# A change to a kernel

A Trainium2 kernel in Tile. Each change is traced through the code before it is run; then its result is given, and at the end why.

## The inputs

From the reference program:

~~~python
D_MODEL = 1024
BATCH = 1
SEQ = 256
DEPTH = 2
N_MIXERS = 2
N_ATTN_LAYERS = (DEPTH + 1) // 2
N_SSM_LAYERS = DEPTH // 2
D_FF = 2816
ATTN_HEADS = 16
ATTN_HEAD_DIM = 64
KV_RANK = 256
IDX_HEADS = 8
IDX_HEAD_DIM = 64
TOPK_MAX = 256
Q_BLOCK = 128
ATTN_Q_DIM = ATTN_HEADS * ATTN_HEAD_DIM
ATTN_IN = ATTN_Q_DIM + KV_RANK + IDX_HEADS * IDX_HEAD_DIM + IDX_HEAD_DIM + IDX_HEADS
SSM_INNER = 2 * D_MODEL
SSM_HEAD_DIM = 64
SSM_HEADS = SSM_INNER // SSM_HEAD_DIM
SSM_GROUPS = 4
SSM_STATE = 128
SSM_CONV = 4
SSM_CHUNK = 128
SSM_CONV_DIM = SSM_INNER + 2 * SSM_GROUPS * SSM_STATE
SSM_IN = SSM_INNER + SSM_CONV_DIM + SSM_HEADS
DEEPNORM_ALPHA = (2.0 * DEPTH) ** 0.25
DEEPNORM_BETA = (8.0 * DEPTH) ** -0.25
LN_EPS = 1e-5
RMS_EPS = 1e-6
kernel_name = 'hybrid_dsa_ssd_macaron_deepnorm'
~~~

The reference program's inputs, by name, type and shape:

~~~text
x: float32 [1, 256, 1024]
ln_g: float32 [2, 3, 1024]
ln_b: float32 [2, 3, 1024]
ffn1_w_in: float32 [2, 1024, 5632]
ffn1_w_out: float32 [2, 2816, 1024]
ffn2_w_in: float32 [2, 1024, 5632]
ffn2_w_out: float32 [2, 2816, 1024]
attn_w_in: float32 [1, 1024, 1864]
attn_kv_norm: float32 [1, 256]
attn_w_uk: float32 [1, 16, 64, 256]
attn_w_uv: float32 [1, 16, 256, 64]
attn_w_out: float32 [1, 1024, 1024]
ssm_w_in: float32 [1, 1024, 5152]
ssm_conv_w: float32 [1, 4, 3072]
ssm_conv_b: float32 [1, 3072]
ssm_dt_bias: float32 [1, 32]
ssm_a_log: float32 [1, 32]
ssm_d: float32 [1, 32]
ssm_norm_g: float32 [1, 2048]
ssm_w_out: float32 [1, 2048, 1024]
~~~

## The kernel

This version passes the check below. Parts that the changes do not touch are left out, as marked.

~~~python
from contextlib import ExitStack
import numpy as np
import concourse.bass as bass
import concourse.tile as tile
from concourse import mybir
from concourse._compat import with_exitstack
from concourse.masks import make_identity
F32 = mybir.dt.float32
F32R = mybir.dt.float32r
AF = mybir.ActivationFunctionType
ALU = mybir.AluOpType
AX = mybir.AxisListType
D = 1024
SEQ = 256
DEPTH = 2
DK = D // 128
FF = 2816
NJ = FF // 128
HEADS = 16
HD = 64
KVR = 256
IH = 8
TOPK = 64
INNER = 2048
SH = 32
SG = 4
ALPHA = (2.0 * DEPTH) ** 0.25
LN_EPS = 1e-5
RMS_EPS = 1e-6
MASKED = -1e30
TAKEN = -3e38
OQ, OC, OQI, OKI, OWI = 0, 1024, 1280, 1792, 1856
OZ, OXS, OB, OCC, ODT = 0, 2048, 4096, 4608, 5120
NA_ATTN = KVR + IH + HD
class Plan:
    def __init__(self):
        self.raws, self.forms = [], []
    def raw(self, a):
        self.raws.append(a)
        return len(self.raws) - 1
    def append(self, a):
        self.forms.append((self.raw(a), None, False))
        return self.forms[-1][0]
    def sum(self, r, other, dma=False):
        self.forms.append((r, other, dma))
WIDE = 2
LAG = 6
SEVEN = (8, 12, 16)
MOST = 2500
def ffn_steps():
    steps, j, o = [], 2 * WIDE, 0
    while j < NJ:
        kind, n = ('S', 4) if j in SEVEN else ('R', 1)
        j += n
        outs = list(range(o, min(o + 4, max(o, j - LAG))))
        o += len(outs)
        steps.append((kind, j - n, outs))
    assert o == NJ - LAG, o
    return steps
def ffn_units(ws, wi, wo, wide, lag):
    def colblk(c0):
        return wi[:, c0:c0 + 128]
    def ktile(blk):
        n = blk.shape[1]
        return blk.reshape(DK, 128, n).transpose(1, 0, 2)
    def out_unit(j):
        ws.append(wo[j * 128:(j + 1) * 128])
    for w in range(wide):
        j = 2 * w
        blk = np.concatenate([wi[:, j * 128:(j + 2) * 128], wi[:, FF + j * 128:FF + (j + 2) * 128]], axis=1)
        t = ktile(blk)
        for k in range(0, DK, 2):
            ws.append(t[:, k:k + 2].reshape(128, -1))
    def quarter(j, kh):
        blk = np.concatenate([wi[:, j * 128:(j + 2) * 128], wi[:, FF + j * 128:FF + (j + 2) * 128]], axis=1)
        t = ktile(blk)
        return [t[:, k:k + 2].reshape(128, -1) for k in (4 * kh, 4 * kh + 2)]
    for kind, j, outs in ffn_steps():
        if kind == 'S':
            outs = outs + [None] * (4 - len(outs))
            def out():
                o = outs.pop(0)
                if o is not None:
                    out_unit(o)
            b11 = [ws.append(a) for a in quarter(j, 0)]
            b12 = [ws.raw(a) for a in quarter(j + 2, 0)]
            for i in range(2):
                ws.sum(b11[i], b12[i])
            out()
            b22 = [ws.append(a) for a in quarter(j + 2, 1)]
            for i in range(2):
                ws.sum(b11[i], b22[i])
            out()
            for i in range(2):
                ws.sum(b12[i], b22[i], True)
            b21 = [ws.append(a) for a in quarter(j, 1)]
            out()
            for i in range(2):
                ws.sum(b11[i], b21[i], True)
            out()
        else:
            ws.append(ktile(colblk(j * 128)).reshape(128, -1))
            ws.append(ktile(colblk(FF + j * 128)).reshape(128, -1))
            for o in outs:
                out_unit(o)
    for j in range(NJ - lag, NJ):
        out_unit(j)
def a_units(ws, blk, per):
    t = blk.reshape(DK, 128, -1).transpose(1, 0, 2)
    for k in range(0, DK, per):
        n = min(per, DK - k)
        ws.append(t[:, k:k + n].reshape(128, -1))
def b_units(ws, wi, c0, n):
    for c in range(c0, c0 + n * 128, 128):
        ws.append(wi[:, c:c + 128].reshape(DK, 128, 128).transpose(1, 0, 2).reshape(128, -1))
def attn_units(ws, wi, uk, uv, wo):
    blk = np.concatenate([wi[:, OC:OC + KVR], wi[:, OWI:OWI + IH], wi[:, OKI:OKI + HD]], axis=1)
# ... lines 118 to 122 left out
    for w in (ukt, uvt):
        for r in range(2):
            ws.append(w[r * 128:(r + 1) * 128])
    b_units(ws, wi, OQ + 512, 4)
    for k in range(8):
        ws.append(wo[k * 128:(k + 1) * 128])
def ssd_units(ws, wi, wo):
    def zcol(g):
        return wi[:, OZ + g * 512:OZ + (g + 1) * 512]
    def out(g, k0, k1):
        for k in range(4 * g + k0, 4 * g + k1):
            ws.append(wo[k * 128:(k + 1) * 128])
    def xs(g, i0, i1):
        b_units(ws, wi, OXS + g * 512 + i0 * 128, i1 - i0)
# ... lines 137 to 150 left out
WARM = 3
FILL = 2
def all_units(v):
    ws = Plan()
    ffn_units(ws, v['ffn1_w_in'][0], v['ffn1_w_out'][0], WIDE, LAG)
    attn_units(ws, v['attn_w_in'][0], v['attn_w_uk'][0], v['attn_w_uv'][0], v['attn_w_out'][0])
    ffn_units(ws, v['ffn2_w_in'][0], v['ffn2_w_out'][0], WIDE, LAG)
    ffn_units(ws, v['ffn1_w_in'][1], v['ffn1_w_out'][1], WIDE, LAG)
    ssd_units(ws, v['ssm_w_in'][0], v['ssm_w_out'][0])
    ffn_units(ws, v['ffn2_w_in'][1], v['ffn2_w_out'][1], WIDE, LAG)
    return ws
class Weights:
    def __init__(self, nc, raw_tile, split_pool, src, widths, forms, slots, raws):
        self.nc, self.raw_tile, self.sp, self.src = nc, raw_tile, split_pool, src
        self.widths, self.forms, self.slots, self.raws = widths, forms, slots, raws
        self.offs = np.concatenate([[0], np.cumsum(np.array(widths) * 128)]).tolist()
        self.n, self.nraw = len(forms), len(widths)
        self.loaded = self.summed = self.made = self.done = self.dead = self.debt = 0
        self.defer = False
# ... lines 170 to 176 left out
        for u, f in enumerate(forms):
            self.prior[u] = last.get(f[0], (-1, None))
            last[f[0]] = (u, u)
            if f[1] is not None:
                last[f[1]] = (last.get(f[1], (-1, None))[0], u)
            for r in f[:2]:
                if r is not None:
                    self.uses[r] = self.uses.get(r, 0) + 1
    def parts(self, u):
        w = self.widths[self.forms[u][0]]
        return [(0, w // 2), (w // 2, w // 2)] if u == 0 else [(0, w)]
    def load(self):
        r = self.loaded
        w = self.widths[r]
        t = self.raw_tile("raw")
        for c, n in self.parts(0) if r == 0 else [(0, w)]:
            self.nc.sync.dma_start(t[:, c:c + n], bass.AP(tensor=self.src.tensor, offset=self.offs[r] + c,
                                                          ap=[[w, 128], [1, n]]))
        self.raw[r] = t
        self.loaded += 1
    def used(self, r):
        self.uses[r] -= 1
        if not self.uses[r]:
            self.raw.pop(r)
            self.dead += 1
    def owe(self, cols):
        self.debt += cols
    def product(self):
        self.debt = max(self.debt - 2400, 0)
    def add(self, u):
        r, other, _ = self.forms[u]
        self.nc.gpsimd.dma_start(self.raw[r], self.raw[other], accum_op=ALU.add)
        self.used(other)
        self.added.add(u)
        self.adds.remove(u)
    def early(self):
        for u in self.adds[:8]:
            r, other, _ = self.forms[u]
            form, use = self.prior[u]
            if max(r, other) < self.loaded and max(form, -1) < self.made and form not in self.late \
                    and (use is None or use < self.summed):
                self.add(u)
    def sum(self):
        u = self.summed
        r, other, dma = self.forms[u]
        while self.loaded <= max(r, other or 0):
            self.load()
        if other is not None and u not in self.added:
            held = [i for i, v in enumerate(self.late) if self.forms[v][0] == r]
            if held:
                self.lows(len(self.late) - 1 - held[-1])
            if dma:
                self.add(u)
# ... lines 230 to 233 left out
        self.summed += 1
    def sums(self, ahead=2):
        self.early()
        while self.summed < min(self.n, self.made + ahead):
            u = self.summed
            form = self.prior[u][0]
            if self.forms[u][1] is not None and u not in self.added and (form >= self.made or form in self.late):
                return
            self.sum()
        self.early()
    def make(self, between=None):
# ... lines 245 to 250 left out
        h = self.sp.tile([128, 1024], F32R, name=f"wh{u}", tag="wh", bufs=self.slots)
        lo = self.sp.tile([128, 1024], F32R, name=f"wl{u}", tag="wl", bufs=self.slots)
        for c, n in self.parts(u):
            if u in self.scale:
                nc.scalar.activation(h[:, c:c + n], raw[:, c:c + n], AF.Copy, scale=self.scale[u])
            else:
                nc.scalar.copy(h[:, c:c + n], raw[:, c:c + n])
            if between:
                nc.vector.tensor_sub(lo[:, c:c + n], raw[:, c:c + n], h[:, c:c + n].bitcast(F32))
                if not c:
                    between()
        if u in self.by_dma:
            nc.scalar.activation(lo, raw, AF.Copy, scale=-1.0)
            nc.gpsimd.dma_start(lo.bitcast(F32), raw, accum_op=ALU.add)
        if between or u in self.by_dma:
            self.used(r)
        else:
            self.late.append(u)
        self.hl[u] = (h, lo)
        self.made += 1
        self.owe(w)
    def lows(self, keep=0):
        while len(self.late) > max(keep, 0):
            u = self.late.pop(0)
            h, lo = self.hl[u]
            r = self.forms[u][0]
# ... lines 277 to 286 left out
    def prefetch(self):
        while self.loaded < self.nraw and self.loaded < self.dead + self.raws:
            self.load()
    def highs(self, n=1):
        while n and self.made < self.n and self.made < self.done + self.slots:
            self.make()
            n -= 1
    def pump(self, n=1, now=False, most=None):
        now = now or not self.defer
        if not now:
            self.lows()
        while n and self.made < self.n and self.made < self.done + self.slots:
            if most is not None and self.debt > most and self.made > self.done + 5:
                break
            self.make()
            n -= 1
        if now:
            self.lows()
        else:
            self.sums()
    def get(self, u):
        while self.made <= u:
            assert self.made < self.done + self.slots, (u, self.done)
            self.make()
        if u in self.late:
            self.lows(len(self.late) - 1 - self.late.index(u))
        return self.hl[u]
    def retire(self, upto):
        for u in [u for u in self.hl if u < upto]:
            self.free(u)
    def free(self, u):
        self.hl.pop(u)
        self.done += 1
def head_banks(n, per, base=0):
    return [[base + b + p + 2 * i for i in range(per)] for b in range(0, n, 2 * per) for p in range(2)]
def bcast_rows(ap, off, n):
    return bass.AP(tensor=ap.tensor, offset=ap.offset + off, ap=[[0, 128], [1, n]])
@with_exitstack
def trunk_kernel(ctx: ExitStack, tc: tile.TileContext, widths, forms, x, ln_g, ln_b, wts, kvg, convp,
                 dt_bias, a_log, d_skip, norm_g, out):
    nc = tc.nc
    SLOTS, RAWS = 10, 4
    consts = ctx.enter_context(tc.tile_pool(name="consts", bufs=1))
    ring = ctx.enter_context(tc.tile_pool(name="ring", bufs=1))
    wk = ctx.enter_context(tc.tile_pool(name="wk", bufs=1))
    dram = ctx.enter_context(tc.tile_pool(name="dram", bufs=1, space=bass.MemoryType.DRAM))
    psum = ctx.enter_context(tc.tile_pool(name="psum", bufs=1, space=bass.MemoryType.PSUM))
    ctx.enter_context(tc.manual_schedule())
    cnt = [0]
    def nm(s):
        cnt[0] += 1
        return f"{s}_{cnt[0]}"
    def f4(s):
        return wk.tile([128, 1024], F32, name=nm(s), tag="f4", bufs=12)
    def f2(s):
        return wk.tile([128, 512], F32, name=nm(s), tag="f2", bufs=9)
    def f1(s):
        return wk.tile([128, 256], F32, name=nm(s), tag="f1", bufs=6)
    def r2(s):
        return wk.tile([128, 512], F32R, name=nm(s), tag="r2", bufs=10)
    def tiny(s, n=32):
        return wk.tile([128, n], F32, name=nm(s), tag=f"tiny{n}", bufs=14 if n == 32 else 4)
    def consts_w(s):
        return wk.tile([128, 64], F32, name=nm(s), tag="sp" + s, bufs=1)
    def pmm():
        return psum.tile([128, 512], F32, name=nm("pmm"), tag="pmm", bufs=2)
    spare = [0]
    def pspare(n):
        spare[0] = (spare[0] + 1) % (n + 2)
        if spare[0] < 2:
            return pmm()
        a, b = divmod(spare[0] - 2, 2)
        return psum.tile([128, 512], F32, name=nm("psp"), tag=f"acc{a}{b}", bufs=1)
    def ptr():
        return psum.tile([128, 512], F32, name=nm("ptr"), tag="ptr", bufs=2)
    W = Weights(nc, f4, ring, wts, widths, forms, SLOTS, RAWS)
    xs_ = [consts.tile([128, D], F32, name=f"x{t}") for t in range(2)]
    def load_x(eng, t, hf):
        c = slice(hf * 512, (hf + 1) * 512)
        eng.dma_start(xs_[t][:, c], x[0, t * 128:(t + 1) * 128, c])
# ... lines 367 to 374 left out
    half = consts.tile([128, 1], F32, name="half")
    nc.vector.memset(half, 0.5)
    nc.scalar.activation(half, half, AF.Silu)
    ident = consts.tile([128, 128], F32, name="ident")
    make_identity(nc, ident)
    warm = ptr()
    def warm_up(n):
        for i in range(n):
            nc.tensor.transpose(warm[:, (i % 4) * 128:(i % 4 + 1) * 128], ident, ident)
    warm_up(10)
    tri = consts.tile([128, 128], F32, name="tri")
# ... lines 386 to 388 left out
    after = consts.tile([128, 128], F32, name="after")
    nc.gpsimd.memset(after, 1.0)
    nc.gpsimd.affine_select(after, after, pattern=[[-1, 128]], compare_op=ALU.is_gt, fill=0.0,
                            base=0, channel_multiplier=1)
    cbias = consts.tile([128, 128], F32, name="cbias")
# ... lines 394 to 396 left out
    mhalf = consts.tile([128, 1], F32, name="mhalf")
    nc.gpsimd.memset(mhalf, -0.5)
    kvg_sb = consts.tile([128, 2], F32, name="kvg_sb")
    nc.gpsimd.dma_start(kvg_sb, kvg)
    convp_sb = consts.tile([128, 5, 24], F32, name="convp_sb")
    nc.gpsimd.dma_start(convp_sb, convp)
    dtb = consts.tile([128, SH], F32, name="dtb")
    nc.gpsimd.dma_start(dtb, bcast_rows(dt_bias, 0, SH))
    al = consts.tile([128, SH], F32, name="al")
    nc.gpsimd.dma_start(al, bcast_rows(a_log, 0, SH))
    ng_sb = consts.tile([128, 16], F32, name="ng_sb")
    nc.gpsimd.dma_start(ng_sb, norm_g)
    dsk = consts.tile([128, SH], F32, name="dsk")
    nc.gpsimd.dma_start(dsk, bcast_rows(d_skip, 0, SH))
    def rsqrt_pool(src, eps, scale=1.0):
        n = src.shape[1]
        e = tiny("rse")
        nc.gpsimd.tensor_scalar(e[:, :n], src, float(scale), float(eps), op0=ALU.mult, op1=ALU.add)
        o = tiny("rs")
        nc.gpsimd.tensor_tensor(o[:, :n], e[:, :n], mhalf.to_broadcast([128, n]) if n > 1 else mhalf, op=ALU.pow)
        return o[:, :n]
    def split_psum(H, L, ps):
        nc.scalar.copy(H, ps)
        nc.vector.tensor_sub(L, ps, H.bitcast(F32))
    def mm3(ps, lh, ll, rh, rl, first, last, on=False):
        nc.tensor.matmul(ps, lh, rh, start=first, stop=False, skip_group_check=on)
        nc.tensor.matmul(ps, lh, rl, start=False, stop=False, skip_group_check=on)
        nc.tensor.matmul(ps, ll, rh, start=False, stop=last, skip_group_check=on)
    class XT:
        def __init__(self, ff=False):
            self.ff, self.ps, self.forms = ff, {}, {}
            self.HL = wk.tile([128, DK, 2 * SEQ], F32R, name=nm("xT"), tag="xT", bufs=1)
            self.H, self.L = self.HL[:, :, :SEQ], self.HL[:, :, SEQ:]
        def fill(self, t, hfs=(0, 1)):
            for hf in hfs:
                if self.ff:
                    ps = self.ps[t, hf] = psum.tile([128, 512], F32, name=nm("pxT"), tag=f"acc{t}{hf}", bufs=1)
                else:
                    ps = ptr()
                for i in range(4):
                    k = 4 * hf + i
                    nc.tensor.transpose(ps[:, i * 128:(i + 1) * 128], xs_[t][:, k * 128:(k + 1) * 128], ident)
                sl = (slice(None), slice(4 * hf, 4 * hf + 4), slice(t * 128, (t + 1) * 128))
                split_psum(self.H[sl], self.L[sl], ps.rearrange("p (k t) -> p k t", k=4))
        def sums(self, i):
            if not i:
                self.tmp = f4("xq")
            a, b = self.tmp[:, :512], self.tmp[:, 512:]
            def high(name, o):
                self.forms[name] = [wk.tile([128, 512], F32R, name=nm("xf"), tag="f2", bufs=9) for _ in range(2)]
                nc.scalar.copy(self.forms[name][0], o)
            def low(name, o):
                nc.vector.tensor_sub(self.forms[name][1], o, self.forms[name][0].bitcast(F32))
            if i == 0:
                nc.scalar.copy(b, self.ps[1, 0])
            elif i == 1:
                nc.vector.tensor_sub(a, b, self.ps[1, 1])
                nc.vector.tensor_sub(b, self.ps[0, 0], b)
            elif i == 2:
                high("Q1", a)
                high("S3", b)
            elif i == 3:
                low("Q1", a)
                low("S3", b)
                nc.vector.tensor_sub(a, a, self.ps[0, 0])
            elif i == 4:
                high("S2", a)
            elif i == 5:
                low("S2", a)
                nc.vector.tensor_add(a, a, self.ps[0, 1])
            elif i == 6:
                high("Q4", a)
            else:
                low("Q4", a)
        def side(self, name):
            if name in self.forms:
                H, L = self.forms[name]
                return lambda k: (H[:, k * 128:(k + 1) * 128], L[:, k * 128:(k + 1) * 128])
            t, c = int(name[1]) - 1, int(name[2]) - 1
            sl = slice(t * 128, (t + 1) * 128)
            return lambda k: (self.H[:, 4 * c + k, sl], self.L[:, 4 * c + k, sl])
    def load_ln(i):
        g, b = f4("lng"), f4("lnb")
        nc.gpsimd.dma_start(g, bcast_rows(ln_g, i * D, D))
        nc.gpsimd.dma_start(b, bcast_rows(ln_b, i * D, D))
        return g, b
    def layernorm(t, acc, c, gb, store=False, rest=None, mid=None, pre=None):
# ... lines 484 to 486 left out
        def add(c0, c1, a):
            nc.vector.scalar_tensor_tensor(x_[:, c0:c1], a, c / ALPHA, x_[:, c0:c1], op0=ALU.mult, op1=ALU.add)
        w = D // 2 if rest is None else D // 4
        n = D // w
        for i in range(n):
            if i * w % 512 == 0:
                add(i * w, i * w + 512, acc[i * w // 512])
            if rest is not None and i == n - 1:
                add(i * w, D, rest)
            if pre and i == n - 1:
                pre()
            nc.vector.bn_stats(st[:, i * 6:i * 6 + 6], x_[:, i * w:(i + 1) * w])
# ... lines 499 to 504 left out
        def center(sl):
            nc.vector.scalar_tensor_tensor(x_[:, sl], x_[:, sl], mv[:, 0:1], g[:, sl],
                                           op0=ALU.subtract, op1=ALU.mult)
        def scale(sl):
            nc.vector.scalar_tensor_tensor(x_[:, sl], x_[:, sl], rstd, b[:, sl], op0=ALU.mult, op1=ALU.add)
            if store:
                nc.sync.dma_start(out[0, t * 128:(t + 1) * 128, sl], x_[:, sl])
# ... lines 512 to 520 left out
    def accs(only=None):
        return {t: [psum.tile([128, 512], F32, name=nm("acc"), tag=f"acc{t}{h}", bufs=1) for h in range(2)]
                for t in range(2) if only in (None, t)}
    def proj_a(ps, xT, t, u0, n, per, retire, k0=0, k1=DK):
        for k in range(k0, k1):
            H, L = W.get(u0 + k // per)
            c = (k % per) * n
            sl = slice(t * 128, (t + 1) * 128)
            mm3(ps, xT.H[:, k, sl], xT.L[:, k, sl], H[:, c:c + n], L[:, c:c + n], k == 0, k == DK - 1)
            if retire and (k % per == per - 1 or k == DK - 1):
                W.retire(u0 + k // per + 1)
    def proj_b(ps, xT, u, retire=True):
        H, L = W.get(u)
        for k in range(DK):
            c = slice(k * 128, (k + 1) * 128)
            mm3(ps, H[:, c], L[:, c], xT.H[:, k, :], xT.L[:, k, :], k == 0, k == DK - 1)
        if retire:
            W.retire(u + 1)
    def proj_w(ps, xT, u):
        H, L = W.get(u)
        for k in range(DK):
            nc.tensor.matmul(ps, H[:, k * 128:(k + 1) * 128], xT.HL[:, k, :], start=k == 0, stop=False)
        for k in range(DK):
            nc.tensor.matmul(ps[:, :SEQ], L[:, k * 128:(k + 1) * 128], xT.H[:, k, :], start=False, stop=k == DK - 1)
        W.retire(u + 1)
    def out_k(acc, t, lh, ll, u, first, last):
        H, L = W.get(u)
        for hf in range(2):
            c = slice(hf * 512, (hf + 1) * 512)
            mm3(acc[t][hf], lh, ll, H[:, c], L[:, c], first, last)
    def tail(acc, c, gb, ks, u, lhs, first, last, hook=None, early=0, ff=False):
        n = len(ks)
        nxt = None
        m = 0 if last else n - 3
# ... lines 555 to 558 left out
        for t in range(2):
            for s, (i, hf) in enumerate(order[t]):
                if s == n and not t and hook:
                    hook()
                if s == n + FILL and t and not last:
                    nxt = XT(ff)
                    nxt.fill(0)
                H, L = W.get(u + i)
                if t and hf and last:
                    continue
                cs = slice(hf * 512, (hf + 1) * 512)
                mm3(acc[t][hf], *lhs(ks[i], t), H[:, cs], L[:, cs], first and i == 0, i == n - 1)
                if t and hf:
                    W.free(u + i)
                    if s < 2 * n - 2:
# ... lines 574 to 577 left out
            if t and last:
                rest = pmm()[:, :256]
                for q, ps in enumerate((acc[t][1][:, :256], rest)):
                    ws = slice(512 + q * 256, 768 + q * 256)
                    for i, k in enumerate(ks):
                        H, L = W.get(u + i)
                        mm3(ps, *lhs(k, t), H[:, ws], L[:, ws], q == 1 and i == 0, i == n - 1)
            if t:
                W.lows(len(W.late) - 2)
            layernorm(t, acc[t], c, gb, last, rest, (lambda: W.lows(len(W.late) - 1)) if t and not last else None)
            if not t:
                W.highs(8)
                W.lows()
        return nxt
    def ffn(xT, u0, ln_i, first=False, last=False, ff=False):
        W.raws = 7
        W.defer = False
        W.debt = 0
        u = u0
        hH, hL = {}, {}
        for w in range(WIDE):
            hH[w], hL[w] = r2("hH"), r2("hL")
        queue = []
        def later(f, d=1):
            while len(queue) < d:
                queue.append([])
            queue[d - 1].append(f)
        def items():
            for f in queue.pop(0) if queue else []:
                f()
        def step(n=2):
            items()
            W.pump(n, most=MOST)
        def tr(t, w, h):
            pt = psum.tile([128, 512], F32, name=nm("pht"), tag=f"acc1{t}", bufs=1) if w < WIDE else ptr()
            for i in range(2):
                nc.tensor.transpose(pt[:, i * 128:(i + 1) * 128], h[:, i * 128:(i + 1) * 128], ident)
            v = pt[:, :256].rearrange("p (j t) -> p j t", j=2)
            sl = (slice(None), slice(None), slice(t * 128, (t + 1) * 128))
            H, L = [a[w].rearrange("p (j t) -> p j t", j=2)[sl] for a in (hH, hL)]
            nc.scalar.copy(H, v)
            return lambda: nc.vector.tensor_sub(L, v, H.bitcast(F32))
        def glu(t, w, c, sil=None):
            g, h = (c[:, :256], c[:, 256:]) if sil is None else (sil, f1("h"))
            nc.scalar.activation(g, c[:, :256], AF.Silu)
            def mul():
                nc.vector.tensor_mul(h, c[:, 256:], g)
                W.owe(800)
                later(lambda: later(tr(t, w, h)), 4 if w < WIDE and not first else 2)
            later(mul)
        def wide(t, w, ps, k0, k1):
            proj_a(ps, xT, t, u + 4 * w, 512, 2, t == 1, k0, k1)
        if first:
            W.make(between=lambda: xT.fill(0, [0]))
            warm_up(WARM)
            xT.fill(1, [0])
            for w in range(WIDE):
                ps = [ptr(), ptr()] if w else [pmm(), pmm()]
                for k in range(0, DK, 2):
                    for t in range(2):
                        if (w, k, t) == (0, 0, 1):
                            W.pump(1, now=True)
                        if (w, k) == (0, 2):
                            xT.fill(t, [1])
                            W.pump(1 + 2 * t, now=True)
                        if (w, k, t) == (0, 4, 1):
                            W.pump(3, now=True)
                        wide(t, w, ps[t], k, k + 2)
                    if w:
                        items()
                        W.pump(1, now=True)
                for t in range(2):
                    glu(t, w, ps[t], f1("sil"))
                if not w:
                    for i in range(8):
                        later(lambda i=i: xT.sums(i), 1 + i)
        else:
            for t in range(2):
                for w in range(WIDE):
                    ps = pmm()
                    if t:
                        for k in range(0, DK, 2):
                            wide(t, w, ps, k, k + 2)
                            if k % 4:
                                W.product()
                            if k + 2 < DK:
                                step(1)
                            W.defer = True
                    else:
                        wide(t, w, ps, 0, 5)
                        items()
                        if w == WIDE - 1:
                            W.lows()
                            xT.fill(1)
                            for i in range(8):
                                later(lambda i=i: xT.sums(i), 1 + i)
                        wide(t, w, ps, 5, DK)
                        items()
                    glu(t, w, ps, f1("sil"))
                    if t:
                        step(1)
        W.defer = True
        u += 4 * WIDE
        acc = {}
        def lhs(j, t):
            s = slice((j % 2) * 256 + t * 128, (j % 2) * 256 + (t + 1) * 128)
            return hH[j // 2][:, s], hL[j // 2][:, s]
        def out_pieces(jjs):
            nonlocal u
            for jj in jjs:
                if not acc:
                    acc.update(accs())
                for t in range(2):
                    out_k(acc, t, *lhs(jj, t), u, jj == 0, False)
                W.product()
                u += 1
                W.retire(u)
                step()
        def product(ps, name, first):
            nonlocal u
            side = xT.side(name)
            for k in range(4):
                H, L = W.get(u + k // 2)
                c = slice((k % 2) * 512, (k % 2 + 1) * 512)
                mm3(ps, *side(k), H[:, c], L[:, c], first and not k, k == 3, not first)
            u += 2
            W.product()
            W.retire(u)
        def one(j):
            nonlocal u
            bank = pmm if j % 2 == 0 else ptr
            if j % 2 == 0:
                hH[j // 2], hL[j // 2] = r2("hH"), r2("hL")
            H, L = [a[j // 2][:, (j % 2) * 256:(j % 2 + 1) * 256] for a in (hH, hL)]
            g, h = f1("gate"), f1("h")
            def half(o):
                nonlocal u
                ps = bank()
                proj_w(ps, xT, u)
                W.product()
                u += 1
                nc.scalar.copy(o, ps[:, SEQ:])
                return lambda: nc.vector.tensor_add(o, ps[:, :SEQ], o)
            def mul():
                nc.vector.tensor_mul(h, h, g)
                W.owe(1400)
                later(lambda: nc.scalar.copy(H, h))
                later(lambda: nc.vector.tensor_sub(L, h, H.bitcast(F32)), 2)
            later(half(g))
            step()
            later(lambda: nc.scalar.activation(g, g, AF.Silu))
            later(half(h))
            later(mul, 2)
            step()
        def seven(j, outs):
            outs = outs + [None] * (4 - len(outs))
            def out():
                o = outs.pop(0)
                if o is not None:
                    out_pieces([o])
            w = j // 2
            for i in (w, w + 1):
                hH[i], hL[i] = r2("hH"), r2("hL")
            X, Y, Z = pmm(), pmm(), None
            c1, c2 = f4("c1"), f4("c2")
            p1, u2, u3, y5 = c1[:, :512], c1[:, 512:], c2[:, :512], c2[:, 512:]
            def c12():
                nc.vector.tensor_sub(u2, Y, u2)
                W.owe(600)
                later(lambda: glu(0, w + 1, u2))
            def c22():
                nc.vector.tensor_sub(y5, y5, u3)
                W.owe(600)
                later(lambda: glu(1, w + 1, y5))
            def c11():
                nc.vector.tensor_add(p1, Z, p1)
                W.owe(600)
                later(lambda: glu(0, w, p1))
            product(X, "A11", True)
            product(Y, "Q1", True)
            nc.scalar.copy(p1, X)
            nc.scalar.copy(y5, Y)
            step(4)
            out()
            product(Y, "Q4", False)
            step()
            product(X, "S2", False)
            nc.scalar.copy(u2, X)
            later(c12)
            step()
            out()
            product(X, "S3", False)
            nc.scalar.copy(u3, X)
            later(c22)
            step()
            Z = ptr()
            product(Z, "A12", True)
            later(c11)
            step()
            out()
            product(X, "A22", False)
            glu(1, w, X, f1("sil"))
            step()
            out()
        for kind, j, outs in ffn_steps():
            W.raws = 9 if j < 18 else 7
            if kind == 'S':
                seven(j, outs)
            else:
                one(j)
                out_pieces(outs)
        while queue:
            items()
        gb = load_ln(ln_i)
        return u + LAG, tail(acc, 0.5, gb, list(range(NJ - LAG, NJ)), u, lhs, False, last, ff=ff)
    def attention(xT, u, ln_i):
        kiT = f1("kiT")
# ... lines 795 to 798 left out
        def latent(t):
            ps = pmm()
            proj_a(ps[:, :NA_ATTN], xT, t, u, NA_ATTN, 3, t == 1)
            lt[t] = f2("lt")
            nc.scalar.copy(lt[t][:, :NA_ATTN], ps[:, :NA_ATTN])
            sq = f1("sq")
            ss[t] = tiny("ss")
            nc.scalar.activation(sq, lt[t][:, :KVR], AF.Square, accum_out=ss[t][:, 0:1])
        def latent_norm(t):
            rc = rsqrt_pool(ss[t][:, 0:1], RMS_EPS, 1.0 / KVR)
            ki[t] = f1("ki")
            nc.vector.tensor_copy(ki[t][:, :128].rearrange("p (a d) -> p a d", a=2),
                                  lt[t][:, KVR + IH:NA_ATTN][:, None, :].to_broadcast([128, 2, HD]))
            wi = lt[t][:, KVR:KVR + IH]
            nc.vector.tensor_scalar(wi, wi, IH ** -0.5, None, op0=ALU.mult)
            nc.vector.tensor_scalar(lt[t][:, :KVR], lt[t][:, :KVR], rc, None, op0=ALU.mult)
        def qi_wide(t, k0, k1, ps):
            proj_a(ps, xT, t, uq, 512, 2, t == 1, k0, k1)
            if k1 == DK:
                qs[t] = f2("qs")
                nc.scalar.copy(qs[t], ps)
        def latent_tr(t):
            ts_ = slice(t * 128, (t + 1) * 128)
            pt = ptr()
            for i in range(2):
                nc.tensor.transpose(pt[:, i * 128:(i + 1) * 128], lt[t][:, i * 128:(i + 1) * 128], ident)
# ... lines 825 to 831 left out
            cfv = cf.rearrange("p (r s) -> p r s", r=2)
            nc.scalar.copy(cv[0], cfv)
            nc.vector.tensor_sub(cv[1], cfv, cv[0].bitcast(F32))
        def qi_tr(t):
            pt = ptr()
            for i in range(4):
                nc.tensor.transpose(pt[:, i * 128:(i + 1) * 128], qs[t][:, i * 128:(i + 1) * 128], ident)
            nc.scalar.copy(qiT.rearrange("p (k t) -> p k t", k=4)[:, :, t * 128:(t + 1) * 128],
                           pt.rearrange("p (k t) -> p k t", k=4))
        latent(0)
# ... lines 842 to 861 left out
        def score_pair(t, b):
            nk = 128 * (t + 1)
            per = 512 // nk
            if not b:
                score[t] = f1("sc")
            hss = head_banks(IH, per)[2 * b:2 * b + 2]
            ps = [ptr(), ptr()]
            for i in range(per):
                for q in range(2):
# ... lines 871 to 893 left out
        def topk(t, r0, r1):
            nk = 128 * (t + 1)
            sc = score[t]
            for r in range(r0, r1):
                m8 = tiny("m8")
                nc.vector.max(out=m8[:, :8], in_=sc[:, :nk])
                nc.vector.match_replace(out=sc[:, :nk], in_to_replace=m8[:, :8], in_values=sc[:, :nk],
                                        imm_value=TAKEN)
            if r1 == TOPK // 8:
                m = mb[t] = f1("mb")
                nc.vector.tensor_scalar(m[:, :nk], sc[:, :nk], -2e38, MASKED, op0=ALU.is_gt, op1=ALU.mult)
                nc.vector.tensor_add(m[:, nk - 128:nk], m[:, nk - 128:nk], cbias)
# ... lines 906 to 909 left out
        def q_tile(i):
            ps = pspare(2)
            uu = u + i if i < 4 else u + 4 + i
            proj_b(ps[:, :256], xT, uu, False)
            nc.scalar.copy(qv[i // 4][:, i % 4, :], ps[:, :256])
            W.free(uu)
            W.pump(2 if i < 4 else 1)
        def k_pair(m2):
            ps = pspare(2)
            for i in range(2):
                m = 2 * m2 + i
                for r in range(2):
                    H, L = W.get(uk + r)
                    c = slice(m * 128, (m + 1) * 128)
                    rs = slice(r * 256, (r + 1) * 256)
                    mm3(ps[:, i * 256:(i + 1) * 256], H[:, c], L[:, c], cT[0][:, rs], cT[1][:, rs], r == 0, r == 1)
            nc.scalar.copy(kT[m2 // 2][:, (m2 % 2) * 512:(m2 % 2 + 1) * 512], ps)
        def v_half(t, hf):
            ps = pspare(2)
            c = slice(hf * 512, (hf + 1) * 512)
            for r in range(2):
                H, L = W.get(uv + r)
                s = slice(r * 256 + t * 128, r * 256 + (t + 1) * 128)
                mm3(ps, cT[0][:, s], cT[1][:, s], H[:, c], L[:, c], r == 0, r == 1)
            nc.scalar.copy(v[t][:, c], ps)
        sums = [tiny("sums") for _ in range(2)]
        rsum = [tiny("rsum") for _ in range(2)]
        oT, po, lgs, pTs = {}, {}, {}, {}
        def pair_heads(t, hf, b):
            return head_banks(8, 512 // (128 * (t + 1)), 8 * hf)[2 * b:2 * b + 2]
        def logits(t, hf, b, now=True):
            hss = pair_heads(t, hf, b)
            nk, per = 128 * (t + 1), len(hss[0])
            bank = pmm if t else lambda: pspare(2)
            ps = [bank(), bank()]
# ... lines 945 to 963 left out
        def exps(t, hs, lg, mx):
            nk = 128 * (t + 1)
            for i, h in enumerate(hs):
                c = slice(i * nk, (i + 1) * nk)
                nc.scalar.activation(lg[:, c], lg[:, c], AF.Exp, bias=mx[:, h:h + 1], scale=-1.0,
                                     accum_out=sums[t][:, h:h + 1])
        def normalise(t, hf, b):
            hss = pair_heads(t, hf, b)
            nk = 128 * (t + 1)
            s = slice(hss[0][0], hss[1][-1] + 1)
            nc.vector.reciprocal(rsum[t][:, s], sums[t][:, s])
            for q in range(2):
                for i, h in enumerate(hss[q]):
                    c = slice(i * nk, (i + 1) * nk)
                    nc.vector.tensor_scalar(lgs[t, hf, b][q][:, c], lgs[t, hf, b][q][:, c], rsum[t][:, h:h + 1], None,
                                            op0=ALU.mult)
        def p_tr(t, hf, b):
            pTs[t, hf, b] = []
            for lg in lgs.pop((t, hf, b)):
                pt = ptr()
                for i in range(4):
                    nc.tensor.transpose(pt[:, i * 128:(i + 1) * 128], lg[:, i * 128:(i + 1) * 128], ident)
                pT = f2("pT")
                nc.scalar.copy(pT, pt)
                pTs[t, hf, b].append(pT)
        def pv(t, hf, b):
            hss = pair_heads(t, hf, b)
            if not b:
                po[t, hf] = psum.tile([128, 512], F32, name=nm("po"), tag=f"acc1{hf}", bufs=1)
# ... lines 993 to 1001 left out
        def o_split(t, hf):
            oT[t, hf] = (r2("oH"), r2("oL"))
            split_psum(*oT[t, hf], po[t, hf])
        def lhs(k, t):
            s = slice((k % 4) * 128, (k % 4 + 1) * 128)
            H, L = oT[t, k // 4]
            return H[:, s], L[:, s]
        def out_part(k, hf, t):
            if not acc:
                acc.update(accs(0))
            H, L = W.get(uo + k)
            cs = slice(hf * 512, (hf + 1) * 512)
            mm3(acc[t][hf], *lhs(k, t), H[:, cs], L[:, cs], k == 0, k == 7)
        def out_both(k, t):
            for hf in range(2):
                out_part(k, hf, t)
# ... lines 1018 to 1094 left out
        acc[1] = [psum.tile([128, 512], F32, name=nm("acc"), tag="acc10", bufs=1)]
# ... lines 1096 to 1101 left out
        acc[1].append(psum.tile([128, 512], F32, name=nm("acc"), tag="acc11", bufs=1))
# ... lines 1103 to 1120 left out
    def ssd(xT, u, ln_i):
# ... lines 1122 to 1125 left out
        scr = dram.tile([2, SH, 128], F32, name="scr")
# ... lines 1127 to 1129 left out
        def soft_a():
            for t in range(2):
                v = dtr[:, t * 32:(t + 1) * 32]
                p.tensor_add(v, v, dtb)
            p.tensor_scalar(ab, dtr, 0.0, None, op0=ALU.min)
            p.tensor_scalar(dt, dtr, 0.0, None, op0=ALU.max)
            p.tensor_sub(ab, ab, dt)
# ... lines 1137 to 1176 left out
        def z0(t, c):
            if not t and not c:
                zs[0] = f4("zs")
            ps = pspare(4)
            proj_a(ps[:, :272], xT, t, u + 3 * c, 272, 3, False)
            if t:
                for i in range(3):
                    W.free(u + 3 * c + i)
            if c == 0:
                nc.scalar.copy(dtr[:, t * 32:(t + 1) * 32], ps[:, :32])
                return lambda: nc.scalar.activation(zs[0][:, t * 512:t * 512 + 240], ps[:, 32:272], AF.Silu)
            return lambda: nc.scalar.activation(zs[0][:, t * 512 + 240:t * 512 + 512], ps[:, :272], AF.Silu)
        zps, turn = {}, [0]
        def xbank():
            turn[0] += 1
            return psum.tile([128, 512], F32, name=nm("pxs"), tag=("acc00", "acc01", "acc10")[turn[0] % 3], bufs=1)
        def z_half(g, t, i, uu):
# ... lines 1194 to 1196 left out
            for k in range(4 * i, 4 * i + 4):
                H, L = W.get(uu + k // 2)
# ... lines 1199 to 1208 left out
        def decay_load(t, g):
            M[t, g] = f4("M")
            nc.gpsimd.dma_start(M[t, g], scr[t:t + 1, g * 8:(g + 1) * 8, :].rearrange("o h l -> o (h l)")
                                .to_broadcast([128, 1024]))
        bT, cTt = f4("bT"), f4("cTt")
        late = []
        def flush():
            while late:
                nc.scalar.activation(*late.pop(0), AF.Silu)
        def conv(ps, i, out_t):
            w = convp_sb
            a = f1("cv")
            nc.scalar.activation(a, ps[:, :256], AF.Identity, bias=w[:, 4, i:i + 1], scale=w[:, 3, i:i + 1])
            flush()
            for s in range(1, 4):
                nc.vector.scalar_tensor_tensor(a[:, s:], ps[:, :256 - s], w[:, 3 - s, i:i + 1], a[:, s:],
                                               op0=ALU.mult, op1=ALU.add)
            late.append((out_t, a))
        def bc_tile(i):
            ps = xbank()
            proj_b(ps[:, :256], xT, u + 10 + i, False)
            W.free(u + 10 + i)
            dst = bT if i < 4 else cTt
            conv(ps, 16 + i, dst[:, (i % 4) * 256:(i % 4 + 1) * 256])
            W.pump(1 + i % 2)
        cbm = f4("cbm")
        cross = f2("cross")
        def cb_cross():
            pt = pspare(4)
            for g in range(SG):
                c = slice(g * 256 + 128, g * 256 + 256)
                nc.tensor.matmul(pt[:, g * 128:(g + 1) * 128], bT[:, g * 256:g * 256 + 128], cTt[:, c],
                                 start=True, stop=True)
            nc.scalar.copy(cross, pt)
        def cb(t):
            pt = pspare(4)
            for g in range(SG):
                c = slice(g * 256 + t * 128, g * 256 + (t + 1) * 128)
                nc.tensor.matmul(pt[:, g * 128:(g + 1) * 128], bT[:, c], cTt[:, c], start=True, stop=True)
            nc.vector.tensor_mul(cbm[:, t * 512:(t + 1) * 512].rearrange("p (g l) -> p g l", g=SG),
                                 pt.rearrange("p (g l) -> p g l", g=SG),
                                 tri[:, None, :].to_broadcast([128, SG, 128]))
        acc = {}
        def hv(ap):
            return ap.rearrange("p (h d) -> p h d", h=8)
        def hb(ap, g):
            return ap[:, g * 8:(g + 1) * 8][:, :, None].to_broadcast([128, 8, 64])
        def decay_seg(t, g, on_act=False):
            m = M[t, g]
            for h in range(8):
                hs = slice(h * 128, (h + 1) * 128)
                a = acs[t][:, g * 8 + h:g * 8 + h + 1]
                if on_act:
                    nc.scalar.activation(m[:, hs], m[:, hs], AF.Relu, bias=a, scale=-1.0)
                else:
                    nc.vector.tensor_scalar(m[:, hs], m[:, hs], a, 0.0, op0=ALU.subtract, op1=ALU.min)
        def decay_exp(t, g, on_act=False):
            nc.scalar.activation(M[t, g], M[t, g], AF.Exp, scale=-1.0 if on_act else 1.0)
        def decay_cb(t, g):
            mv = M[t, g].rearrange("p (h l) -> p h l", h=8)
            nc.vector.tensor_mul(mv, mv, cbm[:, None, t * 512 + g * 128:t * 512 + (g + 1) * 128]
                                 .to_broadcast([128, 8, 128]))
        yT = {}
        y, xd, xe, ss = {}, {}, {}, {}
        def x_tok(t, g):
            if t:
                pt = ptr()
            elif g < 3:
                pt = psum.tile([128, 512], F32, name=nm("pxt"), tag="acc11", bufs=1)
            else:
                pt = pmm()
            for i in range(4):
                nc.tensor.transpose(pt[:, i * 128:(i + 1) * 128], xsT[g][i][:, t * 128:(t + 1) * 128], ident)
            y[t], xd[t] = f2("xdt"), f2("xtok")
            nc.vector.tensor_mul(hv(y[t]), hv(pt), hb(dt[:, t * 32:(t + 1) * 32], g))
            nc.vector.tensor_mul(hv(xd[t]), hv(pt), hb(dsk, g))
        def x_end(g):
            xe[g] = f2("xe")
            nc.vector.tensor_mul(hv(xe[g]), hv(y[0]), hb(dend, g))
        def diag(t, g):
            m = M.pop((t, g))
            py = ptr()
            for h in range(8):
                nc.tensor.matmul(py[:, h * 64:(h + 1) * 64], m[:, h * 128:(h + 1) * 128],
                                 y[t][:, h * 64:(h + 1) * 64], start=True, stop=True)
            return py
        def carry(g):
            po = ptr()
            nc.tensor.matmul(po, cross[:, g * 128:(g + 1) * 128], xe[g], start=True, stop=True)
            nc.vector.tensor_mul(hv(xe[g]), hv(po), hb(eacs, g))
            nc.vector.tensor_add(xd[1], xd[1], xe[g])
        def gate(t, g, py):
            nc.vector.tensor_add(y[t], py, xd[t])
            nc.vector.tensor_mul(y[t], y[t], zs[g][:, t * 512:(t + 1) * 512])
        def square(t):
            ss[t] = tiny("ss")
            nc.scalar.activation(xd[t], y[t], AF.Square, accum_out=ss[t][:, 0:1])
        def root(t):
            ss[t] = rsqrt_pool(ss[t][:, 0:1], RMS_EPS, 1.0 / 512)
        def norm(t):
            nc.scalar.activation(y[t], y[t], AF.Copy, scale=ss[t])
        def y_tr(t, g):
            pt = ptr()
            for i in range(4):
                nc.tensor.transpose(pt[:, i * 128:(i + 1) * 128], y[t][:, i * 128:(i + 1) * 128], ident)
            yT[g, t] = (r2("yH"), r2("yL"))
            split_psum(*yT[g, t], pt)
        def xs_tile(g, i, uu):
            if not i:
                xsT[g] = []
            ps = xbank() if g < 3 else pmm()
            proj_b(ps[:, :256], xT, uu, False)
            W.free(uu)
            o = wk.tile([128, 256], F32, name=nm("xsT"), tag="xsT", bufs=5)
            conv(ps, g * 4 + i, o)
            xsT[g].append(o)
            W.pump(1)
        def out_piece(k, uu):
            if not acc:
                acc.update(accs())
            for t in range(2):
                H, L = yT[k // 4, t]
                s = slice(k % 4 * 128, (k % 4 + 1) * 128)
                out_k(acc, t, H[:, s], L[:, s], uu, k == 0, False)
            W.free(uu)
            W.pump(1)
# ... lines 1335 to 1376 left out
        py = {}
# ... lines 1378 to 1431 left out
        def late_y():
            y_tr(1, 3)
        def lhs(k, t):
            H, L = yT[k // 4, t]
            s = slice(k % 4 * 128, (k % 4 + 1) * 128)
            return H[:, s], L[:, s]
        gb = load_ln(ln_i)
        return u + 6, tail(acc, 1.0, gb, list(range(10, 16)), u, lhs, False, False, late_y, ff=True)
    xT = XT(True)
    u, xT = ffn(xT, 0, 0, first=True)
    u, xT = attention(xT, u, 1)
    u, xT = ffn(xT, u, 2, ff=True)
    u, xT = ffn(xT, u, 3)
    u, xT = ssd(xT, u, 4)
    u, _ = ffn(xT, u, 5, last=True)
    assert u == W.n, (u, W.n)
_ARGS = ['x', 'ln_g', 'ln_b', 'wts', 'kvg', 'convp', 'dt_bias', 'a_log', 'd_skip', 'norm_g']
def kernel(**inputs):
# ... lines 1450 to 1466 left out
    for name in _ARGS:
        a = np.ascontiguousarray(host[name])
        arrays[f"in_{name}_dram"] = a
        args.append(nc.dram_tensor(f"in_{name}_dram", a.shape, _mybir.dt.from_np(a.dtype),
                                   kind="ExternalInput").ap())
    args.append(nc.dram_tensor("out_0_dram", (1, SEQ, D), _mybir.dt.from_np(np.dtype('float32')),
# ... lines 1473 to 1478 left out
~~~

## The check

Each version is built for the chip and then run in the instruction-level simulator with its race detector on. The run must end, and the outputs must be finite and agree with the reference within bounds. A version can fail by a data race, a semaphore race, a deadlock, NaN or inf, wrong values, a read of memory that it has not written, or a refusal by the build. The simulator fills memory that was never written with NaN and refuses most reads of bytes that still belong to an earlier tile. Tile gives a tile its slot at its first write; tiles of one tag take their slots in the order in which the code first writes them, while other ready work may be reordered; a deadlock over slots is found when the kernel is built.

## Change 1, to the kernel above

~~~diff
--- before.py
+++ after.py
@@ -45,17 +45,13 @@
         self.forms.append((r, other, dma))
 WIDE = 2
 LAG = 6
-SEVEN = (8, 12, 16)
+SEVEN = (4, 8, 12, 16)
 MOST = 2500
 def ffn_steps():
-    steps, j, o = [], 2 * WIDE, 0
-    while j < NJ:
-        kind, n = ('S', 4) if j in SEVEN else ('R', 1)
-        j += n
-        outs = list(range(o, min(o + 4, max(o, j - LAG))))
-        o += len(outs)
-        steps.append((kind, j - n, outs))
-    assert o == NJ - LAG, o
+    steps = []
+    for j in SEVEN:
+        steps.append(('S', j, [j - 2, j - 1, j - 4, j - 3] if j > SEVEN[0] else list(range(j))))
+    steps += [('R', j, []) for j in range(SEVEN[-1] + 4, NJ)]
     return steps
 def ffn_units(ws, wi, wo, wide, lag):
     def colblk(c0):
@@ -609,7 +605,7 @@
             items()
             W.pump(n, most=MOST)
         def tr(t, w, h):
-            pt = psum.tile([128, 512], F32, name=nm("pht"), tag=f"acc1{t}", bufs=1) if w < WIDE else ptr()
+            pt = psum.tile([128, 512], F32, name=nm("pht"), tag=f"acc1{t}", bufs=1) if w < WIDE - t else ptr()
             for i in range(2):
                 nc.tensor.transpose(pt[:, i * 128:(i + 1) * 128], h[:, i * 128:(i + 1) * 128], ident)
             v = pt[:, :256].rearrange("p (j t) -> p j t", j=2)
@@ -620,10 +616,12 @@
         def glu(t, w, c, sil=None):
             g, h = (c[:, :256], c[:, 256:]) if sil is None else (sil, f1("h"))
             nc.scalar.activation(g, c[:, :256], AF.Silu)
+            if sil is not None and w >= WIDE:
+                nc.scalar.copy(h, c[:, 256:])
             def mul():
-                nc.vector.tensor_mul(h, c[:, 256:], g)
+                nc.vector.tensor_mul(h, h if w >= WIDE else c[:, 256:], g)
                 W.owe(800)
-                later(lambda: later(tr(t, w, h)), 4 if w < WIDE and not first else 2)
+                later(lambda: later(tr(t, w, h)), 2 if first or w >= WIDE else 4 - t * w)
             later(mul)
         def wide(t, w, ps, k0, k1):
             proj_a(ps, xT, t, u + 4 * w, 512, 2, t == 1, k0, k1)
@@ -650,7 +648,7 @@
                     glu(t, w, ps[t], f1("sil"))
                 if not w:
                     for i in range(8):
-                        later(lambda i=i: xT.sums(i), 1 + i)
+                        later(lambda i=i: xT.sums(i), 1 + i // 2)
         else:
             for t in range(2):
                 for w in range(WIDE):
~~~

### Trace

**1. The hunks.**
- (a) `SEVEN` gains 4 and `ffn_steps` is rewritten. Steps R4..R7 become S4. The output order, the weight stream order and the time of the first `accs()` call change.
- (b) `tr`: the PSUM tag is `acc1{t}` if `w < WIDE - t`, else `ptr`.
- (c) `glu`: a ScalarE copy PSUM→`h` for `w >= WIDE` with `sil`. The multiply then reads `h`. The transpose delay becomes `2 if first or w >= WIDE else 4 - t * w`.
- (d) First ffn: `xT.sums(i)` is queued at `1 + i // 2` instead of `1 + i`.

**2. Step list.** The new steps are S4 outs [0,1,2,3]; S8 [6,7,4,5]; S12 [10,11,8,9]; S16 [14,15,12,13]; R20 [], R21 []. Outputs 0..15 appear once each, which equals NJ - LAG = 16, and `tail` takes 16..21. Host packing (`ffn_units`) and kernel share `ffn_steps`, and each S still packs b11, b11+b12, out, and so on in the order of `seven`. The first output is jj = 0, so `start` lands on the first matmul of each bank. `W.raws = 9 if j < 18` now also covers S4. Parts of `sum`, `make` and `lows` are left out and are not guessed at.

**3. Why 6,7 precede 4,5 in S8.** In S4, w = 2. Blocks for w+1 = 3 (h 6,7) are finished by `c12` and `c22`. Blocks for w = 2 (h 4,5) come from `c11` and the closing `glu(1, w, X, ...)`. That last mul runs in the following step. Its tr comes two items later, which is S8's `step(4)`, and its low is made in the step after out 6. Output 4 is S8's third, after more steps. The order holds, a middle trip included.

**4. The new ScalarE copy.** `nc.scalar.copy(h, c[:, 256:])` reads 256 fp32 columns of PSUM and writes an `f1` tile in SBUF, which is legal for ScalarE. With `sil` None, `h` is already `c[:, 256:]`, so `tensor_mul(h, h, g)` is the same operation. In the `sil` case `h` is written by the copy before the multiply reads it. Nothing is read unwritten.

**5. Are the combinations ready for S4 in the first ffn?** `side("Q1")` without the form would index `name[2]` of a two-letter name. The queue after w = 0 is [mul00, mul10, s0, s1], [s2, s3], [s4, s5], [s6, s7]. The w = 1 loop calls `items()` after k = 0, 2, 4, 6; name these I1..I4.
- I1: mul00, mul10, s0, s1. Each mul queues its tr at distance 2, thus in I3.
- I2: s2, s3.
- I3: s4, s5, tr00, tr10.
- I4: s6, s7, sub00, sub10.

All four fills were issued before w = 1. Q1, S3, S2 and Q4 have highs and lows before S4 starts. Each `tensor_sub` or `tensor_add` there has at most one PSUM input. That question closes.

**6. Tags of tr00 and tr10 in I3.** tr00 takes `acc10`. The earlier tile `ps[1,0]` was last read by s0 in I1. tr10 has w = 0 < 1 and takes `acc11`, whose `ps[1,1]` was last read in s1. Both pht tiles are finished by sub00/sub10 in I4. These are clean.

**7. The w = 1 blocks of the first ffn.** After the w = 1 k loop, `glu(0,1)` and `glu(1,1)` run, and each calls `later(mul)`. The queue was empty after I4, so it is [[mul01, mul11]]. No `items()` follows before S4. Inside `seven(4, [0,1,2,3])`:
- products A11 and Q1, then `step(4)` = I5: mul01 and mul11 run. With `first` true the delay is 2, so the queue becomes [[], [lam01, lam11]].
- `out()` → `out_pieces([0])`: `acc` is empty, so `acc.update(accs())`. `out_k` writes `acc00`, `acc01`, `acc10`, `acc11` with start=True. Its `step()` = I6 pops the empty list.
- product Q4, then `step()` = I7: lam01 calls `tr(0, 1, h)`.

Which tag does it get? The test is `w < WIDE - t`, that is 1 < 2, true. The tag is `acc10`, `bufs=1`.

**8. Can `acc10` be free at I7?** `acc[1][0]` was first written in `out_pieces([0])`. It is accumulated by outputs 1, 2, ..., 15, then by `tail`, and read by `layernorm(1, acc[1], ...)`. The tag has one slot, already given to `acc[1][0]`. The pht tile's first write, a transpose on TensorE, must wait for the release of the accumulator, and the release waits for those later matmuls. The kernel is traced under `tc.manual_schedule()`, so each engine issues its instructions in the order written, and the waiting transpose sits in front of the matmuls that it waits for. Output 2 also needs, for t = 0, `hH[1]`, which this very transpose feeds. The cycle is closed.

**9. Did the former step list escape this?** There R4 ran I5 and I6, R5 ran I7 with tr01 and tr11, and the first output came in R6. `acc10` was handed over in time. Hunk (a) moves the first output to between I5 and I6, and hunk (b) diverts only t = 1, w = 1 to `ptr`.

**10. The other ffns.** Number the items from the one after the t = 0, w = 1 product.
- Sums run in I1..I8, before S4.
- tr00 falls in I4 and tr01 in I6.
- tr10 falls in I9, with its sub in I10.
- mul11 is in I9 and tr11, at 4 - 1 = 3, in I12 on `ptr`.

S4's `step(4)` is I10 and the first output follows, so all three `acc1x` pht tiles are finished by then. Output 2 comes after I13, where the last low is made. These calls hold; the fault belongs to `first=True`.

**11. Weighing.** The steps, the forms and the added copy hold. The `acc10` request at I7 of the first ffn does not depend on timing: the queue arithmetic is fixed when the code is traced. A slot cycle should be reported when the kernel is built, before any value exists. The forecast is a deadlock.

Verdict before the run: it deadlocks (chance of passing: 4 in 100).

### Result

The version deadlocked.

~~~text
DeadlockException: Deadlock detected!
Tile pht_66_492 (needed by I-493, InstMatmult from kernel.py::610) is waiting for a slot of tag 'acc10' of pool 'psum' (bufs=1); all of that tag's slots are held by acc_62_450.
Tile raw_71_532 (needed by I-533, InstDMACopy from kernel.py::189) is waiting for a slot of tag 'f4' of pool 'wk' (bufs=12); all of that tag's slots are held by c1_56_398, c2_57_399, raw_19_178, raw_21_197, raw_24_226, raw_58_428, raw_59_430, raw_64_468, raw_65_470, raw_68_502, raw_69_504, raw_70_530.
If the tiles on a line above must be live at the same time, raise bufs= for their tag or give some of them another tag.
  line 1472, in kernel: with _tile.TileContext(nc) as tc:
~~~

## Trying a fix

Steps 7 and 8 found this: pht_66 is tr01 of the first ffn, and acc_62 is acc[1][0], which holds the only 'acc10' slot. The full 'f4' tag on the second line is likely backlog. The repair here is to give tr01 a bank outside the accumulators.

~~~diff
--- before.py
+++ after.py
@@ -606,5 +606,5 @@
             W.pump(n, most=MOST)
         def tr(t, w, h):
-            pt = psum.tile([128, 512], F32, name=nm("pht"), tag=f"acc1{t}", bufs=1) if w < WIDE - t else ptr()
+            pt = psum.tile([128, 512], F32, name=nm("pht"), tag=f"acc1{t}", bufs=1) if w < WIDE - max(t, first) else ptr()
             for i in range(2):
                 nc.tensor.transpose(pt[:, i * 128:(i + 1) * 128], h[:, i * 128:(i + 1) * 128], ident)
~~~

With `first` true, both w = 1 transposes take `ptr`. Its two slots held the w = 1 products, whose last reads are mul01 and mul11 in I5. Both new tiles end with the lows in I8, before `Z = ptr()` and before output 2. The w = 0 transposes keep `acc10` and `acc11`, and the other ffns are unchanged. The risk left is a separate cycle on `f4`, whose weight code is partly left out. Chance of passing: 87 in 100.

The patched version passed the check.

The run confirms that tr01's request for `acc10` closed the cycle and that the `f4` line named no cycle of its own; it was not made on a chip. The patch cures the fault and keeps every hunk, giving up only `acc10` for that one transpose, so both w = 1 transposes now share `ptr`. Issuing output 0 after tr01 and the low that reads its tile, through the lists of `ffn_steps`, is another place to mend.

## Why change 1 failed

Tile gives a tile its slot at its first write, and tiles of one tag are first written in the order of the code; both rules come from the check's statement. A tile on a tag with `bufs=1` must therefore not be needed by work that the current holder still waits for, nor, in an order fixed by `tc.manual_schedule`, be written ahead of that work on the same engine.

Before the change, the first output came in R6, after the w = 1 transposes in R5, so these tiles were finished before the accumulators took over the tag.

On a chip. The build stops while the instructions are being ordered, so no program exists and nothing reaches a chip.

The trace in hindsight. The forecast was right, by the real cause. Steps 7 and 8 decided it, and both hold. Recounting step 10 gives the same items that it lists, and step 9's account of R4, R5 and R6 also holds. The patched version keeps the change's `glu` and `sums` lines and its step list, so the doubts closed in steps 3 to 6 caused no failure there. The trace did not foresee the `f4` line, which vanished together with the cycle. The deadlock finding rested on no left-out line.

To carry over. When a change moves the first write of long-lived accumulators earlier in a deferred-work queue, count the queue items for each caller, `first=True` included. Check that every short-lived tile sharing a bufs=1 tag with them is written and last used without waiting for them if it comes first, or, if it comes after, is neither needed by their remaining work nor written ahead of that work on an engine whose order `tc.manual_schedule` fixes; otherwise give it another tag or issue their first write later.
